# A change to a kernel

A Trainium2 kernel in raw Bass. Each change is traced through the code before it is run; then its result is given, and at the end why.

## The inputs

From the reference program:

~~~python
D_MODEL = 1024
BATCH = 1
SEQ = 2048
DEPTH = 1
D_MIX = D_MODEL
D_MLSTM = D_MIX // 2
D_CONV = D_MIX - D_MLSTM
N_MLSTM_HEADS = 4
HEAD_DIM = D_MLSTM // N_MLSTM_HEADS
CONV_WIDTH = 3
CHUNK = 128
N_EXPERTS = 16
N_GROUPS = 4
EXPERTS_PER_GROUP = N_EXPERTS // N_GROUPS
TOP_K = 2
D_FF_EXPERT = D_MODEL // 2
EXPERT_BLOCK = 128
LN_EPS = 1e-5
ALPHA = (2 * DEPTH) ** 0.25
BETA = (8 * DEPTH) ** -0.25
OFF_Q = 0
OFF_K = OFF_Q + D_MLSTM
OFF_V = OFF_K + D_MLSTM
OFF_O = OFF_V + D_MLSTM
OFF_I = OFF_O + D_MLSTM
OFF_F = OFF_I + N_MLSTM_HEADS
OFF_B = OFF_F + N_MLSTM_HEADS
OFF_C = OFF_B + D_CONV
OFF_X = OFF_C + D_CONV
P_IN = OFF_X + D_CONV
kernel_name = "hybrid_mlstm_shortconv_grouped_moe_deepnorm"
_drawn_inputs = setup_inputs
def setup_inputs(seed: int = 0) -> dict:
    key = jax.random.key(seed)
    ks = jax.random.split(key, 16)
    f32 = jnp.float32
    x = jax.random.normal(ks[0], (BATCH, SEQ, D_MODEL), f32)
    col_scale = jnp.ones((P_IN,), f32).at[OFF_V:OFF_O].set(BETA).at[OFF_X:P_IN].set(BETA)
    w_in = jax.random.normal(ks[1], (DEPTH, D_MODEL, P_IN), f32) * (D_MODEL ** -0.5) * col_scale
    b_in = (0.02 * jax.random.normal(ks[2], (DEPTH, P_IN), f32)).at[:, OFF_F:OFF_B].add(
        jnp.linspace(3.0, 6.0, N_MLSTM_HEADS, dtype=f32))
    conv_w = jax.random.normal(ks[3], (DEPTH, CONV_WIDTH, D_CONV), f32) * (CONV_WIDTH ** -0.5)
    mh_norm_g = 1.0 + 0.02 * jax.random.normal(ks[4], (DEPTH, D_MLSTM), f32)
    w_out = jax.random.normal(ks[5], (DEPTH, D_MIX, D_MODEL), f32) * (D_MIX ** -0.5) * BETA
    ln_mix_g = 1.0 + 0.02 * jax.random.normal(ks[6], (DEPTH, D_MODEL), f32)
    ln_mix_b = 0.02 * jax.random.normal(ks[7], (DEPTH, D_MODEL), f32)
    router_w = jax.random.normal(ks[8], (D_MODEL, N_EXPERTS), f32) * (D_MODEL ** -0.5)
    router_b = 0.01 * jax.random.normal(ks[9], (N_EXPERTS,), f32)
    w_gate = jax.random.normal(ks[10], (DEPTH, N_EXPERTS, D_MODEL, D_FF_EXPERT), f32) * (D_MODEL ** -0.5)
    w_up = jax.random.normal(ks[11], (DEPTH, N_EXPERTS, D_MODEL, D_FF_EXPERT), f32) * (D_MODEL ** -0.5)
    w_down = jax.random.normal(ks[12], (DEPTH, N_EXPERTS, D_FF_EXPERT, D_MODEL), f32) * (D_FF_EXPERT ** -0.5) * BETA
    ln_moe_g = 1.0 + 0.02 * jax.random.normal(ks[13], (DEPTH, D_MODEL), f32)
    ln_moe_b = 0.02 * jax.random.normal(ks[14], (DEPTH, D_MODEL), f32)
    return {"x": x, "w_in": w_in, "b_in": b_in, "conv_w": conv_w, "mh_norm_g": mh_norm_g, "w_out": w_out,
            "ln_mix_g": ln_mix_g, "ln_mix_b": ln_mix_b, "router_w": router_w, "router_b": router_b,
            "w_gate": w_gate, "w_up": w_up, "w_down": w_down, "ln_moe_g": ln_moe_g, "ln_moe_b": ln_moe_b}
def setup_inputs(seed=0):
    import zlib
    import numpy as np
    out = dict(_drawn_inputs(seed))
    spreads = {}
    factors = {'mh_norm_g': 3.752, 'ln_moe_g': 2.744, 'ln_moe_b': 2.873}
    for name, (base, spread) in spreads.items():
        noise = np.random.default_rng([zlib.crc32(name.encode()), seed]).standard_normal(out[name].shape)
        drawn = base * np.exp(spread * noise) if base else spread * noise
        out[name] = __import__('jax').numpy.asarray(drawn.astype(out[name].dtype))
    for name, factor in factors.items():
        out[name] = (out[name] * factor).astype(out[name].dtype)
    return out
~~~

## The kernel

This version passes the check below. Parts that the changes do not touch are left out, as marked.

~~~python
import concourse.bass as bass
from concourse import mybir
from contextlib import ExitStack
P = 128
F32 = mybir.dt.float32
F32R = mybir.dt.float32r
BF16 = mybir.dt.bfloat16
I32 = mybir.dt.int32
ALU = mybir.AluOpType
ACT = mybir.ActivationFunctionType
AX_ = mybir.AxisListType
LN_EPS = 1e-5
# ... lines 13 to 18 left out
COLS = 3
LIST_TILES = (5, 5, 5, 3)
# ... lines 21 to 30 left out
def wait_apart(engine, carrier, sem, value):
    engine.wait_ge(sem, value)
    engine.sem_inc(carrier, 1)
class Kept:
    pass
class Order:
    def __init__(self, engine, sem, per_turn, before=0):
        self.engine, self.sem, self.per_turn, self.before, self.n = engine, sem, per_turn, before, 0
    def step(self, instruction):
        self.n += 1
        instruction.then_inc(self.sem, 1)
    def due(self, turn=0):
        return self.sem, turn * self.per_turn + self.before + self.n
    def wait(self, turn=0):
        self.engine.wait_ge(*self.due(turn))
# ... lines 46 to 48 left out
RT = 4
# ... lines 50 to 54 left out
    v.lg, v.masked, v.first, v.second, v.key, v.prod = (b[:, k * n:(k + 1) * n] for k in range(6))
# ... lines 56 to 60 left out
    v.x1_ready = keep.x1_ready
# ... lines 62 to 71 left out
def routing_constants(pool, keep, ii, own_sem, S):
    own = Order(pool, own_sem, 0)
# ... lines 74 to 95 left out
        own.step(pool.affine_select(out=keep.fold[:], in_=keep.fold[:], compare_op=ALU.not_equal, fill=1.0,
                                    base=-TW * k, pattern=[[-1, N_EXPERTS]], channel_multiplier=1))
    own.step(pool.affine_select(out=keep.before, in_=keep.ones, compare_op=ALU.is_gt, fill=0.0, base=0,
                                pattern=[[1, P]], channel_multiplier=-1))
    own.wait()
def turn_rows(pe, keep, v, n, t, rows):
    pe.wait_ge(v.x1_ready, n * RT + t + 1)
# ... lines 103 to 109 left out
def turned_rows(engine, v, n, t, half):
# ... lines 111 to 113 left out
    engine.activation(dst, src, ACT.Copy).then_inc(v.taken[half], 1)
# ... lines 115 to 124 left out
def logits_taken(act, keep, v, n):
    act.wait_ge(v.logits_ps, n + 1)
    act.activation(v.partial, v.logits[:], ACT.Identity, bias=keep.router_b[:, 0:1]).then_inc(v.partial_done, 1)
# ... lines 128 to 133 left out
def exponentials(act, v, n):
    act.wait_ge(v.centred, n + 1)
    act.activation(v.lg, v.lg, ACT.Exp).then_inc(v.expd, 1)
# ... lines 137 to 152 left out
def centred_logits(dve, keep, v, own, turn, n):
# ... lines 154 to 158 left out
    dve.tensor_tensor(by_token(v.lg), raw, spread(mx, RT, N_EXPERTS), ALU.subtract).then_inc(v.centred, 1)
def choices(dve, keep, v, own, turn, n):
# ... lines 161 to 191 left out
    for top, oh in ((t1, v.first), (t2, v.second)):
# ... lines 193 to 199 left out
    dve.tensor_tensor(v.both[:], v.first, v.second, ALU.add).then_inc(v.chosen, 1)
    own.step(dve.tensor_tensor(v.last_class[:], v.first.rearrange("p (t e) -> p t e", t=RT)[:, :, NE - 1],
# ... lines 202 to 206 left out
    for k, oh in enumerate((v.first, v.second)):
# ... lines 208 to 210 left out
def ranks(dve, keep, v, own, turn, n):
# ... lines 212 to 219 left out
    for k, oh in enumerate((v.first, v.second)):
        do(dve.tensor_tensor(v.prod, oh, v.rank[:], ALU.mult))
        do(dve.tensor_reduce(v.pair_rank[:, k * RT:(k + 1) * RT], by_token(v.prod), AX_.X, ALU.add))
    dve.sem_inc(v.ranked, 1)
# ... lines 224 to 229 left out
def mixer(nc, keep, x, w_in, b_in, conv_w, mh_g, w_out, ln_g, ln_b, router_w, router_b, x1_dram, acc_dram, rows_dram,
          n_groups, alpha):
    S, D = x.shape
# ... lines 233 to 236 left out
    GT = BANK
    NG = S // GT
    NT = GT // P
    KC = D // P
# ... lines 241 to 250 left out
    NB = 9
    ST = 2 * NB
# ... lines 253 to 257 left out
    SLOT = {}
    for c in range(NT):
        for k in range(3):
            n = 3 * c + k
            SLOT[(8 + n // 2, 2 * (n % 2))] = ("S1", "S2", "S3")[k], c
    LAST_Y = 14
    SLOT[(LAST_Y, 0)] = "Y", NT - 1
    for t in range(NT):
        SLOT[(15 + t // 2, 2 * (t % 2))] = "X", t
# ... lines 267 to 277 left out
    with ctx:
# ... lines 279 to 292 left out
        CUR = keep.conv_or_residual
        CT = CUR[:, 0:NT * GT].rearrange("p (t n) -> p t n", t=NT)
        U = CUR[:, NT * GT:].rearrange("p (t n) -> p t n", t=NT)
        R = CUR[:, 0:NT * D].rearrange("p (t n) -> p t n", t=NT)
        lnb = keep.ln_bias
# ... lines 298 to 300 left out
        IG, FF, BR, CM = (sb(n, [NH, GT]) for n in ("row_i", "row_f", "row_b", "row_max"))
# ... lines 302 to 305 left out
        NAT = sb("columns", [P, NT, 4, NH])
# ... lines 307 to 316 left out
        lstat = sb("ln_stats", [P, NT, 2, 6])
        lmv = sb("ln_mean_var", [P, NT, 2])
        lrs = sb("ln_rstd", [P, NT])
# ... lines 320 to 324 left out
        eps = sb("eps", [P, 1])
# ... lines 326 to 328 left out
        lng = sb("ln_gain", [P, D])
# ... lines 330 to 359 left out
        x_in = [sem(f"x_rows_in{k}") for k in range(2)]
        xt_ps = sem("xT_in_psum")
# ... lines 362 to 377 left out
        dt_done = sem("decay_matrix_ready")
# ... lines 379 to 394 left out
        lvar_done = sem("ln_var_ready")
        ln_gained = sem("ln_gain_applied")
        ln_done = sem("ln_normalised")
        x1_out, xa_out = sem("x1_stored"), sem("alpha_x1_stored")
        dve_own = sem("dve_own")
        act_own = sem("act_own")
        pool_own = sem("pool_own")
        pool_idle = sem("pool_wait_carrier")
        dve_idle = sem("dve_wait_carrier")
# ... lines 404 to 413 left out
        def _(sp):
            def load_stage(g, stage, after):
                n = g * ST + stage + after * ST
                if after or stage:
                    sp.wait_ge(split_l, n - 1)
                sp.dma_start(raw[:, stage % 2], w_view(stage)).then_inc(raw_in[stage % 2], 16)
            for t in range(NT):
                sp.dma_start(R[:, t], x[t * P:(t + 1) * P]).then_inc(first_x[t], 16)
            sp.dma_start(wgr[:], w_in[:, OFF_I:OFF_B].rearrange("(c p) n -> p c n", p=P)).then_inc(gates_w_in, 16)
            load_stage(0, 0, 0)
# ... lines 424 to 430 left out
            for dst, row in ((bv, b_in[2 * DM:3 * DM]), (bo, b_in[3 * DM:4 * DM]), (lng, ln_g), (lnb, ln_b)):
                sp.dma_start(dst[:], row.partition_broadcast(P)).then_inc(consts_in, 16)
            sp.wait_ge(router_zero, 1)
# ... lines 434 to 440 stand in the diff
                        sp.wait_ge(exps_in, g + 1)
                        sp.dma_start(rows_dram[0:NH], IG[:]).then_inc(max_out, 16)
                    if stage == 5:
                        sp.wait_ge(zero_out, 4 * 16)
                        sp.sem_inc(sp_idle, 1)
# ... lines 446 to 449 left out
                        sp.dma_start(rows_dram[NH:NH + 1, 0:NH * NT].rearrange("a (h c) -> (a h) c", h=NH), SPR[:])\
                          .then_inc(decay_out, 16)
                    if stage == 6:
# ... lines 453 to 459 stand in the diff
            own = Order(pool, pool_own, POOL_TURN)
            pool.memset(ident[:], 0.0).then_inc(consts_made, 1)
            pool.memset(mask[:], 0.0).then_inc(consts_made, 1)
# ... lines 463 to 467 left out
            routing_constants(pool, keep, XN[:, 0, 0:P].bitcast(I32), stay_own, S)
            pool.memset(XN[:, 0], 0.0).then_inc(stay_made, 1)
            pool.wait_ge(stay_made, 1)
# ... lines 471 to 477 stand in the diff
                wait_apart(pool, pool_idle, max_in, (g + 1) * 16)
                pool.wait_ge(consts_made, 4)
# ... lines 480 to 496 stand in the diff
                    wait_apart(pool, pool_idle, v.x1_ready, g * NT + t + 1)
                    row = g * GT + t * P
                    pool.dma_start(x1_dram[bass.ds(row, P)], R[:, t]).then_inc(x1_out, 16)
                wait_apart(pool, pool_idle, x1_out, (g + 1) * NT * 16)
                for t in range(NT):
                    wait_apart(pool, pool_idle, v.turned, g * NT + t + 1)
                    own.step(pool.tensor_scalar(R[:, t], R[:, t], alpha, None, ALU.mult))
# ... lines 504 to 514 stand in the diff
            def split_stage(g, stage, after):
                n = g * ST + stage + after * ST
                use = g * NB + stage // 2 + after * NB
                act.wait_ge(raw_in[stage % 2], (use + 1) * 16)
                if stage % 2:
                    act.wait_ge(acc_full, g * FULL + stage // 2 * NT + after * FULL)
                else:
                    act.wait_ge(stage_used, use)
                act.activation(wh[:, stage % 2], raw[:, stage % 2], ACT.Copy).then_inc(split_h, 1)
            def take(g, stage, tiles):
                b = stage // 2
                if b not in BY_ACT or stage % 2 == 0:
                    if b == BB and stage % 2:
                        for t in tiles:
                            act.wait_ge(dve_out, g * N_DVE + dve_count(BB) * NT + t + 1)
                            act.activation(yTh[:, NH + t], YC[t % 2], ACT.Copy).then_inc(ych_done, 1)
                    return
                for t in tiles:
                    act.wait_ge(acc_full, g * FULL + b * NT + t + 1)
                    if b == QB:
                        act.activation(qT[:, t], acc[t][:], ACT.Identity, bias=bq[:, t:t + 1]).then_inc(act_out, 1)
                    else:
                        if t == 0:
                            act.wait_ge(xa_out, g * NT * 16)
                        act.activation(CT[:, t], acc[t][:], ACT.Identity, bias=bc_[:, t:t + 1]).then_inc(act_out, 1)
            def xt_tile(g, t, after):
                act.wait_ge(xt_ps, g * NT + t + 1 + after * NT)
                for k in range(2):
                    ins = act.activation(xTh[:, 4 * k:4 * k + 4, t * P:(t + 1) * P],
                                         aux[2 * (t % 2) + k][:].rearrange("p (c n) -> p c n", c=4), ACT.Copy)
                ins.then_inc(xt_h, 1)
            def sigmoid_o(g, t):
                act.wait_ge(dve_out, g * N_DVE + dve_count(OB) * NT + t + 1)
                own.step(act.activation(OG[:, t], OG[:, t], ACT.Exp, scale=-1.0))
                own.wait(g)
                own.step(act.activation(OG[:, t], OG[:, t], ACT.Ln, bias=1.0))
                own.wait(g)
                act.activation(OG[:, t], OG[:, t], ACT.Exp, scale=-1.0).then_inc(o_gate, 1)
            def extra(g, what, c, routed):
                if what == "S1":
                    if c == 0:
                        act.wait_ge(masked, (g + 1) * NH)
                        if routed:
                            act.wait_ge(v.ranked, g)
                    act.wait_ge(s1_ps, g * NT + c + 1)
                    for h in range(NH):
                        ins = act.activation(DT[:, h], MB[:, h, c], ACT.Exp,
                                             bias=NAT[:, c, 3, h:h + 1])
                    ins.then_inc(dt_done, 1)
                if what == "Y" or (what == "S1" and c > 0):
# ... lines 565 to 567 left out
                    for h in range(NH):
                        ins = act.activation(yTh[:, h, cy * P:(cy + 1) * P], a[:, h * P:(h + 1) * P],
                                             ACT.Copy, scale=mhg[:, h:h + 1])
                    ins.then_inc(yh_done, 1)
                if what == "S2":
                    act.wait_ge(num_ps, g * NT + c + 1)
                    act.wait_ge(y_ps, g * NT + c)
                    for h in range(NH):
                        o = (h % 2) * W
                        ins = act.activation(NU[:, h], aux[2 + h // 2][:, o:o + W], ACT.Copy,
                                             scale=NAT[:, c, 0, h:h + 1])
                    ins.then_inc(inter_done, 1)
                    act.wait_ge(var_done, g * NT + c + 1)
                    own.step(act.activation(rstd[:], mv[:, :, 1], ACT.Ln, bias=eps[:, 0:1]))
                    own.wait(g)
                    act.activation(rstd[:], rstd[:], ACT.Exp, scale=-0.5).then_inc(rs_done, 1)
# ... lines 584 to 591 left out
            act.activation(gate_run[0], wgr[:, :, 0:NH], ACT.Copy)
            act.activation(gate_run[1], wgr[:, :, NH:], ACT.Copy).then_inc(gates_w_split, 1)
            for t in range(NT // 2, NT):
                xt_tile(0, t, 0)
# ... lines 596 to 606 stand in the diff
                        own.wait(g)
                        act.activation(CM[:], CM[:], ACT.Ln, bias=1.0).then_inc(f_log, 1)
                    if stage == 3:
                        act.wait_ge(exps_in, g + 1)
                        act.activation(ROWS[0:NH], ROWS[0:NH], ACT.Exp)
                        act.activation(ROWS[32:32 + NH], ROWS[32:32 + NH], ACT.Exp, scale=-1.0)
                        act.activation(ROWS[64:64 + NH], ROWS[64:64 + NH], ACT.Exp)
# ... lines 614 to 627 stand in the diff
                        for t in range(2 * stage - 2, 2 * stage):
                            for half in range(2):
                                turned_rows(act, v, g - 1, t, half)
                    if routed and stage == 3:
# ... lines 632 to 637 stand in the diff
                own.step(act.activation(lrs[:], lrs[:], ACT.Exp, scale=-0.5))
                own.wait(g)
# ... lines 640 to 650 stand in the diff
            def split_stage(g, stage, after):
                n = g * ST + stage + after * ST
                dve.wait_ge(split_h, n + 1)
                dve.tensor_tensor(wl[:, stage % 2], raw[:, stage % 2], wh[:, stage % 2].bitcast(F32),
                                  ALU.subtract).then_inc(split_l, 1)
            def take(g, stage, tiles):
                b = stage // 2
                if stage % 2 == 0 or b in BY_ACT:
                    return
                for t in tiles:
                    dve.wait_ge(acc_full, g * FULL + b * NT + t + 1)
                    a = acc[t][:]
                    ah = acc[t][:].rearrange("p (h n) -> p h n", h=NH)
                    if b == KB:
                        dve.tensor_scalar(kT[:, t], a, bk[:, t:t + 1], DH ** -0.5, ALU.add, ALU.mult)\
                           .then_inc(dve_out, 1)
                    elif b == VB:
                        dve.tensor_tensor(V[:, t, :, 0:DH], ah, bv[:].rearrange("p (h n) -> p h n", h=NH),
                                          ALU.add).then_inc(dve_out, 1)
                    elif b == OB:
                        dve.tensor_tensor(OG[:, t], a, bo[:], ALU.add).then_inc(dve_out, 1)
                    elif b == XB:
                        dve.scalar_tensor_tensor(out=U[:, t, 2:], in0=a, scalar=bx[:, t:t + 1], in1=CT[:, t],
                                                 op0=ALU.add, op1=ALU.mult).then_inc(dve_out, 1)
                    elif b == BB:
                        if t > 1:
                            dve.wait_ge(conv_done, g * NT + t - 1)
                        dve.scalar_tensor_tensor(out=YC[t % 2], in0=a, scalar=bb[:, t:t + 1], in1=CT[:, t],
                                                 op0=ALU.add, op1=ALU.mult).then_inc(dve_out, 1)
                        if t:
                            y_conv_low(g, t - 1)
                        if t == NT - 1:
                            y_conv_low(g, t)
                    else:
                        n0 = (b - OUT0) * BANK
                        if b == OUT0:
                            dve.wait_ge(res_in[t], (g + 1) * 16)
                        dve.scalar_tensor_tensor(out=R[:, t, n0:n0 + BANK], in0=R[:, t, n0:n0 + BANK], scalar=alpha,
                                                 in1=a, op0=ALU.mult, op1=ALU.add).then_inc(dve_out, 1)
                if stage >= 2 * OUT0 + 1:
                    k = b - OUT0
                    dve.wait_ge(dve_out, g * N_DVE + dve_count(b) * NT + tiles.stop)
                    for t in tiles:
                        ins = dve.bn_stats(lstat[:, t, k], R[:, t, k * BANK:(k + 1) * BANK])
                    own.step(ins)
# ... lines 696 to 706 left out
            def y_conv_low(g, t):
                dve.wait_ge(ych_done, g * NT + t + 1)
                dve.tensor_tensor(yTl[:, NH + t], YC[t % 2], yTh[:, NH + t].bitcast(F32), ALU.subtract)\
                   .then_inc(conv_done, 1)
            def xt_tile(g, t, after):
                dve.wait_ge(xt_h, g * NT + t + 1 + after * NT)
                for k in range(2):
                    sl = (slice(None), slice(4 * k, 4 * k + 4), slice(t * P, (t + 1) * P))
                    ins = dve.tensor_tensor(xTl[sl], aux[2 * (t % 2) + k][:].rearrange("p (c n) -> p c n", c=4),
                                            xTh[sl].bitcast(F32), ALU.subtract)
                ins.then_inc(xt_done, 1)
            def extra(g, what, c):
                if what == "S1":
# ... lines 720 to 722 left out
                    dve.wait_ge(dt_done, g * NT + c + 1)
                    dve.tensor_tensor(DT[:], DT[:], aux[1][:].rearrange("p (h n) -> p h n", h=NH),
                                      ALU.mult).then_inc(pt_done, 1)
                if what == "Y" or (what == "S1" and c > 0):
# ... lines 727 to 729 left out
                    for h in range(NH):
                        sl = (slice(None), h, slice(cy * P, (cy + 1) * P))
                        ins = dve.scalar_tensor_tensor(out=yTl[sl], in0=a[:, h * P:(h + 1) * P],
                                                       scalar=mhg[:, h:h + 1], in1=yTh[sl].bitcast(F32),
                                                       op0=ALU.mult, op1=ALU.subtract)
                    ins.then_inc(yl_done, 1)
                if what == "S2":
# ... lines 737 to 755 left out
                    wait_apart(dve, dve_idle, *own.due(g))
                    for h in range(NH):
                        ins = dve.bn_aggr(mv[:, h], stat[:, h])
                    ins.then_inc(var_done, 1)
                    dve.wait_ge(rs_done, g * NT + c + 1)
                    for h in range(NH):
                        ins = dve.tensor_scalar(NU[:, h, 0:DH], NU[:, h, 0:DH], mv[:, h, 0:1], rstd[:, h:h + 1],
                                                ALU.subtract, ALU.mult)
# ... lines 764 to 784 left out
            dve.memset(eps[:], LN_EPS)
# ... lines 786 to 793 left out
            dve.tensor_tensor(gate_run[2], wgr[:, :, 0:NH], gate_run[0].bitcast(F32), ALU.subtract)
            dve.tensor_tensor(gate_run[3], wgr[:, :, NH:], gate_run[1].bitcast(F32), ALU.subtract)\
               .then_inc(gates_w_split, 1)
            for t in range(NT // 2, NT):
                xt_tile(0, t, 0)
# ... lines 799 to 809 stand in the diff
                        own.step(dve.tensor_scalar(CM[:], aux[0][96:96 + NH], bf[:, 0:1], None, ALU.add))
                        own.step(dve.tensor_scalar(FF[:], aux[0][32:32 + NH], 1.0, None, ALU.mult))
                        own.wait(g)
# ... lines 813 to 817 left out
                    if stage == 1:
                        dve.wait_ge(f_log, g + 1)
                        own.step(dve.scalar_tensor_tensor(out=FF[:], in0=FF[:], scalar=0.0, in1=CM[:], op0=ALU.min,
                                                          op1=ALU.subtract))
                        own.wait(g)
                        for c in range(NT):
                            s = slice(c * P, (c + 1) * P)
# ... lines 825 to 827 left out
                        own.step(dve.tensor_tensor(BR[:], IG[:], FF[:], ALU.subtract))
                        own.wait(g)
                        for c in range(NT):
                            s = slice(c * P, (c + 1) * P)
# ... lines 832 to 834 left out
                    if stage == 2:
                        own.wait(g)
                        last = FF[:].rearrange("h (c n) -> h c n", c=NT)[:, :, P - 1]
                        bmax = CM[:].rearrange("h (c n) -> h c n", c=NT)[:, :, P - 1]
                        dve.wait_ge(exps_in, g)
                        own.step(dve.tensor_tensor_scan(MS[:, 1:], bmax, last, MS[:, 0:1], ALU.max, ALU.add))
# ... lines 841 to 844 left out
                        own.step(dve.tensor_tensor(GM[:], last, MS[:, 1:], ALU.subtract))
                        own.wait(g)
                        dve.tensor_tensor(ROWS[0:NH].rearrange("h (c n) -> h c n", c=NT), before, cm3, ALU.subtract)
# ... lines 848 to 859 left out
                    if routed and stage == 4:
                        centred_logits(dve, keep, v, own, g, g - 1)
                        choices(dve, keep, v, own, g, g - 1)
                    if routed and stage == 6:
                        ranks(dve, keep, v, own, g, g - 1)
                        kept_of(dve, keep, v, g - 1)
                    early = range(NT - 1)
                    if stage == Y_CONV:
# ... lines 868 to 881 stand in the diff
                            taps(g, t)
                    take(g, stage, range(early.stop, NT))
                wait_apart(dve, dve_idle, *own.due(g))
                for t in range(NT):
                    ins = dve.bn_aggr(lmv[:, t], lstat[:, t])
                ins.then_inc(lvar_done, 1)
                dve.wait_ge(lvar_done, g + 1)
# ... lines 889 to 900 stand in the diff
                pe.matmul(out, ah, bh, start=first, stop=False)
                pe.matmul(out, ah, bl, start=False, stop=False)
                return pe.matmul(out, al, bh, start=False, stop=last)
            def tile(g, stage, t):
# ... lines 905 to 913 left out
                for k in range(KH):
                    kc = half * KH + k
                    first, last = kc == 0, kc == KC - 1
                    cols = slice(t * P, (t + 1) * P)
                    if b in BY_CHANNEL:
                        ins = three(acc[t][:], wh[:, s, k, cols], wl[:, s, k, cols], sh[:, kc], sl[:, kc], first, last)
                    else:
                        ins = three(acc[t][:], sh[:, kc, cols], sl[:, kc, cols], wh[:, s, k], wl[:, s, k], first, last)
# ... lines 922 to 925 left out
            def xt_tile(g, t, after):
                n = g * NT + t + after * NT
                if after:
                    rows = XN[:, t % 2]
                    pe.wait_ge(x_in[t % 2], (g * (NT // 2) + t // 2 + 1) * 16)
# ... lines 931 to 934 left out
                else:
                    rows = R[:, t]
# ... lines 937 to 942 left out
                ins.then_inc(xt_ps, 1)
            def extra(g, what, c):
                cols = slice(c * P, (c + 1) * P)
# ... lines 946 to 984 left out
            pe.wait_ge(consts_made, 3)
            for t in range(NT):
# ... lines 987 to 993 stand in the diff
                    pe.matmul(aux[0][:], wg[:, cols], xTh[:, k], start=(k == 0), stop=False)
                    ins = pe.matmul(aux[0][:], wg[:, cols], xTl[:, k], start=False, stop=(k == KC - 1))
                ins.then_inc(gates_ps, 1)
                for stage in range(ST):
                    pe.wait_ge(split_l, g * ST + stage + 1)
                    if stage == 5:
                        pe.wait_ge(rows_done, g + 1)
                        for c in range(NT):
                            ins = pe.transpose(aux[3][:, c * P:(c + 1) * P], ROWS[:, c * P:(c + 1) * P], ident[:])
                        ins.then_inc(nat_ps, 1)
                    if stage == LAST_Y + 1:
                        pe.wait_ge(conv_done, (g + 1) * NT)
                    if stage == LAST_Y:
                        pe.wait_ge(yl_done, g * NT + NT - 1)
                    for t in range(NT):
# ... lines 1009 to 1015 stand in the diff
                            if what == "turn":
                                if k == 1:
                                    pe.wait_ge(f_neg, g + 1)
                                turn_rows(pe, keep, v, g - 1, k, R[:, k])
                            elif what == "logits":
                                pe.wait_ge(router_in, 32)
                                logits(pe, keep, v, g - 1)
                            elif what == "fold":
                                fold_logits(pe, keep, v, g - 1)
# ... lines 1025 to 1033 stand in the diff
    KC = D // P
    NG = S // (RT * P)
    ROUNDS = keep.most_rounds
    R = keep.conv_or_residual[:, 0:RT * D].rearrange("p (t n) -> p t n", t=RT)
    ctx = ExitStack()
    with ctx:
# ... lines 1040 to 1062 left out
        n = NG - 1
# ... lines 1064 to 1068 left out
        before = NG - 1
        x1_out, ax_out, ax_done = keep.late_x1, keep.late_acc, sem("alpha_x1_ready")
        made = sem("iotas_made")
        own_sem = sem("dve_own")
# ... lines 1073 to 1075 left out
        def _(sp):
            load_gate_up(sp, keep, w_gate[0], w_up[0])
            load_down(sp, keep, w_down[0])
            for t in range(RT):
                sp.wait_ge(v.x1_ready, before * RT + t + 1)
                row = S - (RT - t) * P
                sp.dma_start(x1_dram[row:row + P], R[:, t]).then_inc(x1_out, 16)
        @block.gpsimd
        def _(pool):
            own = Order(pool, pool_sem, 0)
# ... lines 1086 to 1092 left out
            pool.sem_inc(made, 1)
        @block.scalar
        def _(act):
# ... lines 1096 to 1099 left out
            for t in range(RT):
                act.wait_ge(v.x1_ready, before * RT + t + 1)
                act.activation(AX[:, t], R[:, t], ACT.Copy, scale=alpha).then_inc(ax_done, 1)
                act.wait_ge(ax_done, t + 1)
                row = S - (RT - t) * P
                act.dma_start(acc_dram[row:row + P], AX[:, t]).then_inc(ax_out, 16)
        @block.tensor
        def _(pe):
            for t in range(RT):
                turn_rows(pe, keep, v, before, t, R[:, t])
# ... lines 1110 to 1113 left out
        def _(dve):
            own = Order(dve, own_sem, 0)
# ... lines 1116 to 1118 left out
            def row(t):
                dve.tensor_tensor(R[:, t], R[:, t], keep.ln_bias[:], ALU.add).then_inc(v.x1_ready, 1)
            def take(t):
# ... lines 1122 to 1132 stand in the diff
            own.step(dve.tensor_scalar(keep.quarter[:], quarter[:, 0:1], -4.0, None, ALU.add))
            own.step(dve.tensor_scalar(quarter[:, 1:2], quarter[:, 0:1], -1.0, float(3 * S + 3 + 8 * P), ALU.mult, ALU.add))
            own.step(dve.tensor_copy(keep.repeat[:].rearrange("p (j i) -> p j i", j=P // UT),
# ... lines 1136 to 1148 left out
            own.step(dve.tensor_tensor(fits[:, 1:2], group_most[:, n_groups - 1:], count[:, NE - 1:], ALU.subtract))
# ... lines 1150 to 1166 left out
def load_gate_up(engine, keep, w_gate, w_up):
    half = keep.raw_gu.shape[2] // 2
    for k, w in enumerate((w_gate, w_up)):
        src = w.rearrange("(c p) n -> p c n", p=P)
        for q in range(2):
            c = slice(q * half, (q + 1) * half)
            engine.dma_start(keep.raw_gu[:, k, c], src[:, c]).then_inc(keep.gu_in, 16)
def load_down(engine, keep, w_down):
    src = w_down.rearrange("(c p) n -> p c n", p=P)
    half = keep.raw_dn.shape[1] // 2
    for q in range(2):
        c = slice(q * half, (q + 1) * half)
        engine.dma_start(keep.raw_dn[:, c], src[:, c]).then_inc(keep.dn_in, 16)
def experts(nc, keep, x1_dram, acc_dram, w_gate, w_up, w_down, ln_g, ln_b, out):
    S, D = out.shape
    NE, _, F = w_gate.shape
    KC = D // P
# ... lines 1184 to 1190 left out
    A, B, U = range(COLS)
    AT = (slice(0, P), slice(P, 2 * P), slice(2 * P, CAP))
    ROWS = (P, P, UT)
    LAST = NE - 1
    GROUPS = len(LIST_TILES)
    PG = NE // GROUPS
    NLIST = sum(LIST_TILES)
# ... lines 1198 to 1201 left out
    RTILES = 3
# ... lines 1203 to 1210 left out
    with ctx:
# ... lines 1212 to 1230 left out
        last = done[:, 0:2 * NE].rearrange("p (a e) -> p a e", a=2)
# ... lines 1232 to 1245 left out
        eps = sb("eps", [P, 1])
# ... lines 1247 to 1252 left out
        lng, lnb = free[:, RTILES * D:(RTILES + 1) * D], keep.ln_bias
        spare = raw_gu[:].rearrange("p k c n -> p (k c n)").rearrange("p (t d) -> p t d", d=D)
        R = [free[:, t * D:(t + 1) * D] for t in range(RTILES)] + [spare[:, COLS + t] for t in range(LIST_TILES[-1])]
# ... lines 1256 to 1260 left out
        py = [ps(f"y_psum{k}", [P, BANK]) for k in range(2)]
# ... lines 1262 to 1273 left out
        x_in = [sem(f"x_rows_in{k}") for k in range(COLS)]
# ... lines 1275 to 1289 left out
        act_own = sem("act_own")
        ended, idle = sem("round_ended"), sem("wait_carrier")
        dve_own = sem("dve_own")
# ... lines 1293 to 1295 left out
        def all_ended(engine, r):
            engine.sem_inc(ended, 1)
# ... lines 1298 to 1300 left out
        def _(sp):
            n_rounds = trips(sp)
            with sp.Fori(0, n_rounds) as r:
# ... lines 1304 to 1309 left out
                sp.dma_start(lnb[:], ln_b.partition_broadcast(P)).then_inc(ln_in, 16)
                wait_apart(sp, idle, s_ps, r + 1)
                sp.dma_start(lng, ln_g.partition_broadcast(P)).then_inc(ln_in, 16)
# ... lines 1313 to 1323 left out
                sp.sem_inc(idle, 1)
        @block.gpsimd
        def _(pool):
            def gather(r, e, k):
                n = ROWS[k]
                pool.indirect_dma_start(out=X[0:n, k], out_offset=None, in_=x1_dram,
                                        in_offset=bass.IndirectOffsetOnAxis(
                                            ap=gather_i[0:n, COLS * e + k:COLS * e + k + 1], axis=0))\
                    .then_inc(x_in[k], 16)
# ... lines 1333 to 1350 left out
            def list_rows(r, e):
                if e not in BATCH:
                    return
                for i in BATCH[e]:
                    pool.indirect_dma_start(out=R[row_tile(i)], out_offset=None, in_=acc_dram,
                                            in_offset=bass.IndirectOffsetOnAxis(ap=list_i[:, i:i + 1], axis=0))\
                        .then_inc(rows_in, 16)
            def list_store(r, e):
                if e not in BATCH:
                    return
                for n, i in enumerate(BATCH[e]):
                    wait_apart(pool, idle, normed, r * NLIST + listed_before(e) + n + 1)
                    pool.indirect_dma_start(out=out, out_offset=bass.IndirectOffsetOnAxis(ap=list_i[:, i:i + 1], axis=0),
                                            in_=R[row_tile(i)], in_offset=None, bounds_check=S - 1, oob_is_err=False)\
# ... lines 1365 to 1380 left out
            with pool.Fori(0, n_rounds) as r:
# ... lines 1382 to 1425 left out
        def _(act):
            def split_gu(r, n):
# ... lines 1428 to 1433 left out
                act.activation(wh[:, n % RING].rearrange("p c k n -> p k c n"),
                               raw_gu[:, :, :, f * P:(f + 1) * P], ACT.Copy).then_inc(gu_h, 1)
            def split_dn(r, e):
# ... lines 1437 to 1441 left out
                for v in range(2):
                    act.activation(dh[:, 2 * v:2 * v + 2], raw_dn[:, 2 * v:2 * v + 2], ACT.Copy).then_inc(dn_h, 1)
            def x_high(r, e, k, part):
# ... lines 1445 to 1450 left out
                act.activation(xTh[:, part * n:(part + 1) * n, AT[k]],
                               xT_at[k][part][:, 0:n * ROWS[k]].rearrange("p (c n) -> p c n", c=n), ACT.Copy)\
# ... lines 1453 to 1459 left out
            def h_high(r, e, f):
# ... lines 1461 to 1463 left out
                act.activation(hTh[:, f], hT[:, f], ACT.Copy).then_inc(hh_done, 1)
            def y_half(r, e, k):
# ... lines 1466 to 1470 left out
                act.activation(Y[:, k, 0:BANK], py[0][:], ACT.Copy,
                               scale=gate[:, COLS * e + k:COLS * e + k + 1]).then_inc(y_act, 1)
            def y_quarters(r, e):
# ... lines 1474 to 1478 left out
                act.activation(YU[:], px[1][:, 0:DQ], ACT.Copy, scale=last[:, 1, e:e + 1]).then_inc(yu_done, 1)
# ... lines 1480 to 1484 left out
            def row_rstd(r, e):
# ... lines 1486 to 1491 left out
                act.activation(rstd[:, 0:n], rstd[:, 0:n], ACT.Exp, scale=-0.5).then_inc(rs_done, 1)
            def end_rstd_of(r, n, k):
# ... lines 1494 to 1498 left out
                act.activation(end_rstd[:, k:k + 1], end_rstd[:, k:k + 1], ACT.Exp, scale=-0.5).then_inc(end_rs, 1)
# ... lines 1500 to 1541 left out
        def _(dve):
            DVE_TURN = 104 + NE * FC
            own = Order(dve, dve_own, DVE_TURN)
            def split_gu(r, n):
# ... lines 1546 to 1549 left out
                dve.tensor_tensor(wl[:, n % RING].rearrange("p c k n -> p k c n"),
                                  raw_gu[:, :, :, f * P:(f + 1) * P],
                                  wh[:, n % RING].rearrange("p c k n -> p k c n").bitcast(F32),
                                  ALU.subtract).then_inc(gu_l, 1)
            def split_dn(r, e):
                for v in range(2):
                    dve.wait_ge(dn_h, r * (NE * 2) + 2 * e + v + 1)
                    s = slice(2 * v, 2 * v + 2)
                    dve.tensor_tensor(dl[:, s], raw_dn[:, s], dh[:, s].bitcast(F32), ALU.subtract).then_inc(dn_l, 1)
            def x_low(r, e, k, part):
# ... lines 1560 to 1564 left out
                dve.tensor_tensor(xTl[sl], xT_at[k][part][:, 0:n * ROWS[k]].rearrange("p (c n) -> p c n", c=n),
                                  xTh[sl].bitcast(F32), ALU.subtract).then_inc(xl_done, 1)
# ... lines 1567 to 1571 left out
            def h_low(r, e, f):
                dve.wait_ge(hh_done, r * (NE * FC) + e * FC + f + 1)
                dve.tensor_tensor(hTl[:, f], hT[:, f], hTh[:, f].bitcast(F32), ALU.subtract).then_inc(hl_done, 1)
# ... lines 1575 to 1614 left out
            def tables(r):
# ... lines 1616 to 1642 left out
                dve.tensor_copy(last_i[:], last[:, 0]).then_inc(scatter_ready, 1)
# ... lines 1644 to 1654 left out
            def list_one_hots(r, part):
# ... lines 1656 to 1667 left out
                if part == 2:
# ... lines 1669 to 1674 left out
                    dve.sem_inc(list_oh, 1)
# ... lines 1676 to 1712 left out
            def lists(r):
                row, none = small2[:, 0:NLIST], small2[:, 64:64 + NLIST]
# ... lines 1715 to 1724 left out
                dve.tensor_copy(list_i[:], row).then_inc(lists_done, 1)
            def row_stats(r, e):
# ... lines 1727 to 1733 left out
                wait_apart(dve, idle, *own.due(r))
# ... lines 1735 to 1750 left out
            def end_add(r, k, q):
# ... lines 1752 to 1755 left out
                scale = last[:, 1, LAST:] if k == U else gate[:, c:c + 1]
                own.step(dve.scalar_tensor_tensor(out=part, in0=from_ps, scalar=scale, in1=part,
                                                  op0=ALU.mult, op1=ALU.add))
                wait_apart(dve, idle, *own.due(r))
                own.step(dve.bn_stats(end_stats[:, k, q], part))
            def end_sums(r, k):
# ... lines 1762 to 1769 left out
                wait_apart(dve, idle, *own.due(r))
# ... lines 1771 to 1787 left out
            def end_norm(r, n, k):
                if k == U:
                    dve.wait_ge(quarters_in, r * (2 * QUARTERS * 16) + 2 * QUARTERS * 16)
                gain, bias = (lng_q, lnb_q) if k == U else (lng, lnb[:])
# ... lines 1792 to 1797 left out
            dve.memset(eps[:], LN_EPS).then_inc(eps_made, 1)
# ... lines 1799 to 1857 left out
        def _(pe):
# ... lines 1859 to 1862 left out
            def turn_x(r, e, k):
                if e == NE:
                    return
                wait_apart(pe, idle, x_in[k], r * (NE * 16) + (e + 1) * 16)
# ... lines 1867 to 1970 left out
def hybrid_layer(nc, x, w_in, b_in, conv_w, mh_g, w_out, ln_mix_g, ln_mix_b, router_w, router_b,
                 w_gate, w_up, w_down, ln_moe_g, ln_moe_b, out, alpha, n_groups):
    S, D = x.shape
# ... lines 1974 to 1978 left out
    with ctx:
# ... lines 1980 to 2002 left out
        keep.before, keep.ones = (keep.places[:, k * P // 2:(k + 1) * P // 2].bitcast(BF16) for k in range(2))
# ... lines 2004 to 2006 left out
        keep.x1_ready, keep.turned = sem("x1_ready"), sem("x1T_in_psum")
# ... lines 2008 to 2050 left out
~~~

## The check

Each version is built for the chip and then run in the instruction-level simulator with its race detector on. The run must end, and the outputs must be finite and agree with the reference within bounds. A version can fail by a data race, a semaphore race, a deadlock, NaN or inf, wrong values, a read of memory that it has not written, or a refusal by the build. The simulator fills memory that was never written with NaN and refuses most reads of bytes that still belong to an earlier tile. The race detector takes semaphore waits and drains, with what follows from them, as order. Queue order serves between TensorE's matmuls and transposes, except in the row-tile case below; on another engine it does not order a compute instruction's write after an earlier compute instruction's read, whatever the distance. It also counts as data races, when nothing orders them, two engines on one PSUM bank and 32-partition quadrant, reads included; two matmuls from different row tiles of one tiling mode into one bank and quadrant; and two Pool instructions in which different Q7 cores both read or both write the same 16 partitions, the cores being counted from each operand's start partition. A wait on an engine's compute instruction covers its earlier compute instructions. Most reads of SBUF or PSUM bytes last written under another tensor's name are refused, padding included.

## Change 1, to the kernel above

~~~diff
--- before.py
+++ after.py
@@ -434,7 +434,7 @@
             sp.dma_start(keep.router_w[:, :, 0:N_EXPERTS], router_w.rearrange("(c p) n -> p c n", p=P))\
               .then_inc(router_in, 16)
             sp.dma_start(keep.router_b[0:N_EXPERTS], router_b.rearrange("(e a) -> e a", a=1)).then_inc(router_in, 16)
-            with sp.Fori(0, NG) as g:
+            def group(g, last):
                 for stage in range(1, ST):
                     load_stage(g, stage, 0)
                     if stage == 4:
@@ -453,7 +453,11 @@
                         sp.wait_ge(decay_out, (g + 1) * 16)
                         sp.dma_start(SPB[:].rearrange("p h c -> p (h c)"),
                                      rows_dram[NH, 0:NH * NT].partition_broadcast(P)).then_inc(decay_in, 16)
-                load_stage(g, 0, 1)
+                if not last:
+                    load_stage(g, 0, 1)
+            with sp.Fori(0, NG - 1) as g:
+                group(g, False)
+            group(NG - 1, True)
         POOL_TURN = NT
         @block.gpsimd
         def _(pool):
@@ -471,7 +475,7 @@
             for k in range(4):
                 pool.dma_start(acc_dram[S + k * P:S + (k + 1) * P], XN[:, 0]).then_inc(zero_out, 16)
             pool.wait_ge(consts_in, N_CONSTS)
-            def loads(g):
+            def loads(g, last):
                 def load_next(t):
                     row = (g + 1) % NG * GT + t * P
                     pool.dma_start(XN[:, t % 2], x[bass.ds(row, P)]).then_inc(x_in[t % 2], 16)
@@ -480,17 +484,19 @@
                 for h in range(NH):
                     pool.tensor_tensor(MB[:, h], MB[:, h], mask[:].unsqueeze(1).to_broadcast([P, NT, P]), ALU.add)\
                         .then_inc(masked, 1)
-                wait_apart(pool, pool_idle, dt_done, (g + 1) * NT)
-                for t in range(2):
-                    load_next(t)
+                if not last:
+                    wait_apart(pool, pool_idle, dt_done, (g + 1) * NT)
+                    for t in range(2):
+                        load_next(t)
                 wait_apart(pool, pool_idle, conv_done, (g + 1) * NT)
                 for t in range(NT):
                     pool.dma_start(R[:, t], x[bass.ds(g * GT + t * P, P)]).then_inc(res_in[t], 16)
-                for t in range(2, NT):
-                    wait_apart(pool, pool_idle, xt_ps, g * NT + NT + t - 1)
-                    load_next(t)
+                if not last:
+                    for t in range(2, NT):
+                        wait_apart(pool, pool_idle, xt_ps, g * NT + NT + t - 1)
+                        load_next(t)
             with pool.Fori(0, NG - 1) as g:
-                loads(g)
+                loads(g, False)
                 for t in range(NT):
                     pool.wait_ge(ln_done, g * NT + t + 1)
                     pool.tensor_tensor(R[:, t], R[:, t], lnb[:], ALU.add).then_inc(v.x1_ready, 1)
@@ -504,11 +510,15 @@
                     wait_apart(pool, pool_idle, *own.due(g))
                     pool.dma_start(acc_dram[bass.ds(g * GT + t * P, P)], R[:, t]).then_inc(xa_out, 16)
             assert own.n == POOL_TURN
-            loads(NG - 1)
+            loads(NG - 1, True)
             for stored in (x1_out, xa_out):
                 pool.wait_ge(stored, (NG - 1) * NT * 16)
-            for k in range(2):
-                pool.wait_ge(x_in[k], NG * NT // 2 * 16)
+                pool.sem_inc(pool_idle, 1)
+            for t in range(NT - 1):
+                pool.wait_ge(ln_done, (NG - 1) * NT + t + 1)
+                pool.tensor_tensor(R[:, t], R[:, t], lnb[:], ALU.add).then_inc(v.x1_ready, 1)
+            pool.wait_ge(v.x1_ready, NG * NT - 1)
+            pool.sem_inc(pool_idle, 1)
         @block.scalar
         def _(act):
             own = Order(act, act_own, 0)
@@ -596,11 +606,12 @@
             split_stage(0, 0, 0)
             act.wait_ge(dve_consts, 1)
             act.wait_ge(consts_in, N_CONSTS)
-            def group(g, routed):
+            def group(g, routed, last):
                 for stage in range(ST):
                     if stage == LAST_Y:
                         extra(g, "Y", NT - 1, routed)
-                    split_stage(g, (stage + 1) % ST, (stage + 1) // ST)
+                    if not last or stage + 1 < ST:
+                        split_stage(g, (stage + 1) % ST, (stage + 1) // ST)
                     if stage == 0:
                         act.wait_ge(f_neg, g + 1)
                         own.step(act.activation(CM[:], CM[:], ACT.Exp))
@@ -614,14 +625,14 @@
                         act.activation(SPR[:], SPR[:], ACT.Exp).then_inc(rows_done, 1)
                     if stage in SIGMOID_STAGE[1:]:
                         sigmoid_o(g, SIGMOID_STAGE.index(stage))
-                    if (stage, 0) in SLOT and stage != LAST_Y:
+                    if (stage, 0) in SLOT and stage != LAST_Y and not (last and stage > LAST_Y):
                         extra(g, *SLOT[(stage, 0)], routed)
                     if stage == SIGMOID_STAGE[0]:
                         sigmoid_o(g, 0)
                     early = 0 if stage == Y_CONV else NT - 1
                     take(g, stage, range(early))
                     for t in range(1, NT):
-                        if (stage, t) in SLOT and stage != LAST_Y:
+                        if (stage, t) in SLOT and stage != LAST_Y and not (last and stage > LAST_Y):
                             extra(g, *SLOT[(stage, t)], routed)
                     take(g, stage, range(early, NT))
                     if routed and stage in (1, 2):
@@ -632,6 +643,17 @@
                         logits_taken(act, keep, v, g - 1)
                     if routed and stage == 4:
                         exponentials(act, v, g - 1)
+                if last:
+                    for t in range(NT):
+                        one = slice(t, t + 1)
+                        act.wait_ge(lvar_done, g + t + 1)
+                        own.step(act.activation(lrs[:, one], lmv[:, one, 1], ACT.Ln, bias=eps[:, 0:1]))
+                        own.wait(g)
+                        own.step(act.activation(lrs[:, one], lrs[:, one], ACT.Exp, scale=-0.5))
+                        own.wait(g)
+                        act.wait_ge(ln_gained, g * NT + t + 1)
+                        act.activation(R[:, t], R[:, t], ACT.Copy, scale=lrs[:, one]).then_inc(ln_done, 1)
+                    return
                 act.wait_ge(lvar_done, g + 1)
                 own.step(act.activation(lrs[:], lmv[:, :, 1], ACT.Ln, bias=eps[:, 0:1]))
                 own.wait(g)
@@ -640,11 +662,13 @@
                 for t in range(NT):
                     act.wait_ge(ln_gained, g * NT + t + 1)
                     act.activation(R[:, t], R[:, t], ACT.Copy, scale=lrs[:, t:t + 1]).then_inc(ln_done, 1)
-            group(0, False)
+            group(0, False, False)
             own = Order(act, act_own, own.n, 0)
-            with act.Fori(1, NG) as g:
-                group(g, True)
+            with act.Fori(1, NG - 1) as g:
+                group(g, True, False)
             assert own.n == own.per_turn, own.n
+            own = Order(act, act_own, 0, (NG - 1) * own.n)
+            group(NG - 1, True, True)
         @block.vector
         def _(dve):
             own = Order(dve, dve_own, 0)
@@ -799,11 +823,21 @@
             split_stage(0, 0, 0)
             dve.wait_ge(dve_consts, 1)
             dve.wait_ge(consts_in, N_CONSTS)
-            def group(g, routed):
+            def group(g, routed, last):
                 for stage in range(ST):
                     if stage == LAST_Y:
                         extra(g, "Y", NT - 1)
-                    split_stage(g, (stage + 1) % ST, (stage + 1) // ST)
+                    if not last or stage + 1 < ST:
+                        split_stage(g, (stage + 1) % ST, (stage + 1) // ST)
+                    if last and stage + 1 == ST:
+                        for t in range(NT):
+                            take(g, stage, range(t, t + 1))
+                            wait_apart(dve, dve_idle, *own.due(g))
+                            dve.bn_aggr(lmv[:, t], lstat[:, t]).then_inc(lvar_done, 1)
+                            dve.wait_ge(lvar_done, g + t + 1)
+                            dve.scalar_tensor_tensor(out=R[:, t], in0=R[:, t], scalar=lmv[:, t, 0:1], in1=lng[:],
+                                                     op0=ALU.subtract, op1=ALU.mult).then_inc(ln_gained, 1)
+                        return
                     if stage == 0:
                         dve.wait_ge(gates_ps, g + 1)
                         own.step(dve.tensor_scalar(BR[:], aux[0][64:64 + NH], bi[:, 0:1], None, ALU.add))
@@ -868,14 +902,14 @@
                         dve.wait_ge(num_ps, g * NT + NT)
                         take(g, stage, range(1))
                         early = range(1, 1)
-                    if (stage, 0) in SLOT and stage != LAST_Y:
+                    if (stage, 0) in SLOT and stage != LAST_Y and not (last and stage > LAST_Y):
                         extra(g, *SLOT[(stage, 0)])
                     if stage == Y_CONV - 1:
                         for t in range(NT // 2):
                             taps(g, t)
                     take(g, stage, early)
                     for t in range(1, NT):
-                        if (stage, t) in SLOT and stage != LAST_Y:
+                        if (stage, t) in SLOT and stage != LAST_Y and not (last and stage > LAST_Y):
                             extra(g, *SLOT[(stage, t)])
                     if stage == Y_CONV - 1:
                         for t in range(NT // 2, NT):
@@ -889,12 +923,14 @@
                 for t in range(NT):
                     dve.scalar_tensor_tensor(out=R[:, t], in0=R[:, t], scalar=lmv[:, t, 0:1], in1=lng[:],
                                              op0=ALU.subtract, op1=ALU.mult).then_inc(ln_gained, 1)
-            group(0, False)
+            group(0, False, False)
             first = own.n
             own = Order(dve, dve_own, first + ROUTED_STEPS, -ROUTED_STEPS)
-            with dve.Fori(1, NG) as g:
-                group(g, True)
+            with dve.Fori(1, NG - 1) as g:
+                group(g, True, False)
             assert own.n == own.per_turn, (first, own.n)
+            own = Order(dve, dve_own, 0, first + (NG - 2) * own.n)
+            group(NG - 1, True, True)
         @block.tensor
         def _(pe):
             def three(out, ah, al, bh, bl, first, last):
@@ -987,7 +1023,7 @@
                 xt_tile(0, t, 0)
             pe.wait_ge(dve_consts, 1)
             pe.wait_ge(gates_w_split, 3)
-            def group(g, routed):
+            def group(g, routed, last):
                 pe.wait_ge(xt_done, g * NT + NT)
                 for k in range(KC):
                     cols = slice(k * NH, k * NH + P)
@@ -1009,7 +1045,7 @@
                         if stage == LAST_Y and t == NT - 1:
                             pe.wait_ge(yl_done, g * NT + NT)
                         tile(g, stage, t)
-                        if (stage, t) in SLOT:
+                        if (stage, t) in SLOT and not (last and stage > LAST_Y):
                             extra(g, *SLOT[(stage, t)])
                         if routed and (stage, t) in ROUTE:
                             what, k = ROUTE[(stage, t)]
@@ -1025,9 +1061,10 @@
                             else:
                                 counts(pe, keep, v, g - 1)
             pe.wait_ge(stay_made, 1)
-            group(0, False)
-            with pe.Fori(1, NG) as g:
-                group(g, True)
+            group(0, False, False)
+            with pe.Fori(1, NG - 1) as g:
+                group(g, True, False)
+            group(NG - 1, True, True)
 def route(nc, keep, x1_dram, acc_dram, w_gate, w_up, w_down, n_groups, alpha):
     S, D = x1_dram.shape
     NE = N_EXPERTS
@@ -1122,11 +1159,9 @@
                 dve.wait_ge(v.turned, before * RT + t + 1)
                 dve.tensor_copy(v.x1T[t][:, 4:8], v.banks[t % 2][1][:].rearrange("p (c n) -> p c n", c=4))\
                    .then_inc(v.taken[1], 1)
-            row(0)
-            for t in range(1, RT):
-                row(t)
-                take(t - 1)
-            take(RT - 1)
+            row(RT - 1)
+            for t in range(RT):
+                take(t)
             do(dve.tensor_scalar(quarter_i[:], keep.dump[:], float(-S - 1), None, ALU.add))
             do(dve.tensor_scalar(quarter_i[:], quarter_i[:], 5, None, ALU.arith_shift_right))
             do(dve.tensor_copy(quarter[:, 0:1], quarter_i[:]))
~~~

### Trace

1. Hunks in order.
 - SP: the stage loop becomes `group(g, last)`. It runs for g=0..2 in a `Fori` and once for g=3, where `load_stage(g, 0, 1)` is skipped (raw, raw_in, split_l).
 - Pool `loads`: in the last group the dt_done wait, `load_next` and the xt_ps waits go (XN, x_in).
 - Pool tail: the x_in waits go. Three adds of lnb to R[:, 0..2] with x1_ready, and sem_incs on pool_idle, are added.
 - ACT: the last group skips the stage-0 split and the X slots, and runs its norm tile by tile (lrs, lmv, R, ln_done). The `Order` is rebuilt.
 - DVE: the same skips. Stage 17 of the last group becomes take, bn_aggr and gain for each tile (lstat, lmv, lvar_done, ln_gained). The `Order` is rebuilt.
 - PE: X slots are skipped in the last group, which is peeled.
 - Route, DVE: only `row(3)` remains, followed by four takes.

2. Constants: S=2048, GT=512 (BANK is 512 fp32), so NG=4, NT=RT=4, NB=9, ST=18. The S slots run n=0..11, stages 8 to 13. Y is at (14,0), and X is at (15,0), (15,2), (16,0), (16,2). The test `stage > LAST_Y` drops exactly the four X slots. All three engines use the same test, so no xt_ps, xt_h or xt_done partner is left waiting.

3. Do the raw counts still match? Group 3 stage 0 is loaded by `load_stage(2, 0, 1)`, n=2*18+0+18=54, inside the SP loop. ACT splits it at g=2 stage 17, use=2*9+0+9=27, waiting for raw_in[0] at 28*16. Stages 0, 2, ..., 16 of groups 0 to 2 give 27 loads, plus one for group 3 gives 28. In group 3, stage 17 would only have split the next group's stage 0; ACT and DVE both skip it, and SP does not load it. PE's last wait is split_l at 3*18+18=72, and stages 0..17 of four groups give 72 increments. Closed.

4. xT for group 3: `pe.wait_ge(xt_done, g * NT + NT)` needs 16. The initial four plus 4 in each of g=0,1,2 give 16. Pool's `load_next` in g=0..2 gives each x_in 6 DMAs. PE waits for `(g * (NT // 2) + t // 2 + 1) * 16`, whose largest is (4+1+1)*16=96, so every DMA is waited for by PE. The removed Pool end wait of 8*16 would now never be met, and it is gone.

5. Waits removed with the Pool loads: dt_done at 16, and xt_ps. Does the R load lean on dt_done? R covers CT and U. The kept `wait_apart(... conv_done, (g + 1) * NT)` precedes the R loads and is raised after DVE's conv work. MB receives no later Pool write in group 3. XN receives none either. Nothing else in the printed last-group Pool code needs those waits.

6. ACT `Order`: group 0 gives n0. The loop uses per_turn=n0, so at turn g the wait is g*n0+n, and the assert holds own.n=n0. After g=2 the semaphore stands at 3*n0. The new `before` is (NG-1)*own.n = 3*n0 with per_turn 0, so `own.wait(3)` is 3*n0+n. Correct. The extra steps in the last group (eight where two stood) hit no assert.

7. DVE `Order`: after group 0 the count is first. The loop gives g*(first+R)-R+n, which starts at first for g=1. After g=2 it is first+2*(first+R). The new `before` is first+(4-2)*own.n, the same number. Routed helpers receive `own, g` and count with own.n, which per_turn 0 suits. Their inner lines are left out, as are lines 813-859; only the shown stages 4 and 6 carry routed calls.

8. DVE stage 17, t=0: `take(3, 17, range(0, 1))` waits acc_full, writes the upper half of R[:, 0], waits dve_out at 3*N_DVE+dve_count(8)*4+1, then runs bn_stats into lstat[:,0,1] with an own step. Is lstat[:,0,0] visible? It was written in stage 15 under an earlier own step, so `wait_apart(dve, dve_idle, *own.due(g))` covers it. That wait also covers bn_stats' reads of R before the gain overwrites R. t=1 and t=3 repeat with stop=2 and stop=4. A stale read of lmv as a pointer scalar is a known same-engine hazard in the Trainium skill's Vector engine page; `dve.wait_ge(lvar_done, g + t + 1)` stands between.

9. lvar_done values: groups 0..2 raise 3. The last group raises 4,5,6,7, and the waits are 3+t+1 = 4..7. ACT reads lmv[:, t, 1] after the same value. ln_gained waits 13..16 match 12 earlier plus one per tile. Could the early return skip needed DVE work in stage 17? The printed post-loop work is replaced in full, and stage 17 has no slot.

10. ACT norm: Ln into lrs[:, t], own wait, Exp, own wait, scaled Copy of R. Could Ln overwrite lrs while the group-2 Copy still reads it? That Copy raised ln_done, on which Pool waited before its add, stores and later R reload; DVE waited for res_in before raising dve_out and lvar_done. The chain orders the write. DVE's bn_aggr over lmv follows the same chain after ACT's old read. `lmv[:, one, 1]` is [P,1] and `lrs[:, one]` is [P,1]; both are legal.

11. Pool adds: ln_done at 12+t+1, for t=0..2, orders R[:, t] after ACT. Old DMA reads of R: x1_out and xa_out are waited to 3*4*16=192, and the R reload had to follow them already. Does the next tile's DVE or ACT work overlap R[:, t]? Each touches its own tile. The operands are fp32 in SBUF, with no PSUM. x1_ready goes 13,14,15, and Pool waits 15, NG*NT-1=15.

12. Could the early x1_ready increments satisfy somebody wrongly? PE in group 3 waits for n=2: 9..12, raised by Pool in the loop before 13. Route readers wait 12+t+1: 13,14,15 are Pool's rows 0..2, and 16 is DVE's `row(3)`. R[:,3] receives its bias once, in route; rows 0..2 once, in the mixer. Pool's wait for 15 completes before it leaves the block, so DVE's increment follows it provided the block end joins the engines, which the old route rows already needed for ACT's R. Values stay right.

13. Route takes: take(t) waits turned at 12+t+1. PE turns row t once x1_ready reaches 13+t. DVE issues row(3) first, so PE never depends on a take before x1_ready 16. ACT's half is taken independently. No cycle.

14. Deadlock over peeled groups: PE stage 17 of group 3 fills acc[t] in order. DVE takes t, then waits only on its own engine before the next take. ACT waits for DVE, Pool for ACT, and none waits back. No cycle appears.

15. Weighing: counts, hazards and endings all close on printed lines. The riskiest new access is Pool's in-place add to R[:, t] while other tiles are still being normalised, closed by `pool.wait_ge(ln_done, (NG - 1) * NT + t + 1)`. The residue is in lines left out, such as helpers that take a turn. The forecast is that the check passes.

Verdict before the run: it passes the check (chance of passing: 86 in 100).

### Result

The version deadlocked.

~~~text
DeadlockException: Deadlock detected!
simulate(): machine quiescent with 47 timeline(s) still parked — deadlock:
  core 0 I-1725: parked on SemWait { wait: SyncWait { sync_type: semaphore, id: 133, ant_name: Some("mix_acc_full"), wait_mode: sem_ge_imm, wait_value: Some(33), wait_reg: None }, receive_overhead_ns: 7 }
  core 0 I-371: parked on SemWait { wait: SyncWait { sync_type: semaphore, id: 175, ant_name: Some("mix_ln_normalised"), wait_mode: sem_ge_reg, wait_value: None, wait_reg: Some("Pool_tmp_368") }, receive_overhead_ns: 35 }
  core 0 I-4120: parked on SemWait { wait: SyncWait { sync_type: semaphore, id: 132, ant_name: Some("mix_xT_ready"), wait_mode: sem_ge_imm, wait_value: Some(5), wait_reg: None }, receive_overhead_ns: 29 }
[cut]
~~~

## Trying a fix

The first line is a wait for 33 on `mix_acc_full`: block 8, t=0, group 0, so DVE's `take` in stage 17. The third waits for 5 on `mix_xT_ready`, which is `xt_done`: only four tiles were turned at the start, and a fifth needs DVE's X slot at (15, 0). Pool's wait on `mix_ln_normalised` is further down the chain. DVE passed stage 15 without raising `xt_done`, though `last` came in False. In stage 2 its `group` assigns `last = FF[:].rearrange(...)`, an access pattern that tests true. The added parameter `last` shares that name, so from stage 3 every group drops its X slots and would return early. PE likely waits in `xt_tile`, before stage 17 fills block 8. The flag needs its own name. Renaming the parameter leaves the row's users, printed or left out, alone. The printed `group` bodies of SP, ACT and PE do not reassign it.

~~~diff
--- before.py
+++ after.py
@@ -824,11 +824,11 @@
             dve.wait_ge(dve_consts, 1)
             dve.wait_ge(consts_in, N_CONSTS)
-            def group(g, routed, last):
+            def group(g, routed, closing):
                 for stage in range(ST):
                     if stage == LAST_Y:
                         extra(g, "Y", NT - 1)
-                    if not last or stage + 1 < ST:
+                    if not closing or stage + 1 < ST:
                         split_stage(g, (stage + 1) % ST, (stage + 1) // ST)
-                    if last and stage + 1 == ST:
+                    if closing and stage + 1 == ST:
                         for t in range(NT):
                             take(g, stage, range(t, t + 1))
@@ -903,5 +903,5 @@
                         take(g, stage, range(1))
                         early = range(1, 1)
-                    if (stage, 0) in SLOT and stage != LAST_Y and not (last and stage > LAST_Y):
+                    if (stage, 0) in SLOT and stage != LAST_Y and not (closing and stage > LAST_Y):
                         extra(g, *SLOT[(stage, 0)])
                     if stage == Y_CONV - 1:
@@ -910,5 +910,5 @@
                     take(g, stage, early)
                     for t in range(1, NT):
-                        if (stage, t) in SLOT and stage != LAST_Y and not (last and stage > LAST_Y):
+                        if (stage, t) in SLOT and stage != LAST_Y and not (closing and stage > LAST_Y):
                             extra(g, *SLOT[(stage, t)])
                     if stage == Y_CONV - 1:
~~~

With its own name the flag stays False in groups 0 to 2, so DVE runs the X slots, splits the next stage 0 and ends with one `lvar_done` per group. PE then gets its fifth `xt_done`. In group 3 all engines skip the same slots. The rename adds no wait, instruction or space. The remaining risk is a race in the tile-by-tile ending or at the block's end, which the deadlock may have hidden; the printed counts there close. Chance of passing: 86 in 100.

The patched version passed the check.

The run confirms the name clash as the cause of the deadlock, and no race showed in the tile-by-tile ending. The messages show Pool parked on `ln_done`, but they name no engine for the wait for 5 on `xt_done`; PE's place in `xt_tile` was a guess at left-out lines, marked likely. The sentence that the rename adds no wait or instruction holds only against the program that the change meant. Against the version that failed, DVE's X slots and its split of the next stage 0 come back in groups 0 to 2, with their waits. The patch cures the fault, adds no order beyond what the change meant and gives up no part of the change. The patched version was not run on a chip.

## Why change 1 failed

The deciding rule is Python's name scoping, which the code itself shows: a parameter and a local assigned in the same function are one variable, so tests reached after the assignment see the new value. Before the change `last` was no parameter of DVE's `group`, and nothing printed there tested it, so the assignment hurt nothing.

A chip would hang too, because no emitted instruction supplies the increment that PE needs. The debugging page of the Trainium skill lists unsatisfiable semaphore waits as a cause of hangs.

The trace in hindsight. Step 2 went wrong: "All three engines use the same test, so no xt_ps, xt_h or xt_done partner is left waiting." The text is the same, but on DVE the name has another value after stage 2. That `last` kept its boolean was assumed. The printed assignment to `last`, used again in `own.step(dve.tensor_tensor(GM[:], last, MS[:, 1:], ALU.subtract))`, shows otherwise.

Step 1 is false where it confines DVE's skips and its new stage 17 to the last group: the emitted code has them in every group. Step 3's count of 72 increments on `split_l` is false: DVE's part of the split at stage 17 is skipped in every group, so the emitted code gives 1 + 4*17 = 69. Step 4 counts 4 DVE increments of `xt_done` in each of g=0,1,2; there are none. Step 9 counts 3 `lvar_done` increments from groups 0..2, where the emitted code would give 4 each, and it asked about the early return only for the last group. Step 14's "No cycle appears" rested on these, and so did step 15's claim that counts and endings all close on printed lines. Step 7 is false in calling lines 813-859 left out: several of them are printed, and the assignment to `last` is among them.

The patched version keeps the flag apart from that local, and with it the counts of steps 3, 4 and 9 hold.

To carry over. When a change adds a flag parameter to a long Python builder function, search the whole body for an assignment to that name before evaluating any test on it. Do this separately for each engine's version of the function.
